# A change to a kernel

A Trainium2 kernel in raw Bass. Each change is traced through the code before it is run; then its result is given, and at the end why.

## The inputs

From the reference program:

~~~python
D_MODEL = 1024
BATCH = 1
SEQ = 1024
DEPTH = 2
GRID_W = 64
CTX_LEN = 256
N_MIXERS = 3
EPS = 1e-6
N_MOD = 6
N_HEADS = 16
HEAD_DIM = D_MODEL // N_HEADS
N_KV_HEADS = 4
Q_GROUP = N_HEADS // N_KV_HEADS
Q_BLOCK = 128
ROPE_THETA = 10000.0
POOL_WINDOWS = (2, 4, 8, 16)
N_POOL_GROUPS = len(POOL_WINDOWS)
POOL_GROUP_DIM = D_MODEL // N_POOL_GROUPS
SGU_CHUNK = 128
SGU_WIDTH = D_MODEL
SGU_GROUPS = 8
SGU_GROUP_DIM = SGU_WIDTH // SGU_GROUPS
FFN_HIDDEN = 2816
CONV_WIDTH = 3
kernel_name = "hybrid_interleaved_diffusion_trunk"
_drawn_inputs = setup_inputs
def setup_inputs(seed: int = 0) -> dict:
    key = jax.random.key(seed)
    ks = iter(jax.random.split(key, 32))
    D, F = D_MODEL, FFN_HIDDEN
    n_a = len(range(0, DEPTH, N_MIXERS))
    n_b = len(range(1, DEPTH, N_MIXERS))
    n_c = len(range(2, DEPTH, N_MIXERS))
    nrm = lambda shape, s: jax.random.normal(next(ks), shape, jnp.float32) * s
    gain = lambda shape: 1.0 + nrm(shape, 0.02)
    qkv_w = (N_HEADS + 2 * N_KV_HEADS) * HEAD_DIM
    return {
        "x": nrm((BATCH, SEQ, D), 1.0),
        "c": nrm((BATCH, D), 1.0),
        "ctx": nrm((BATCH, CTX_LEN, D), 1.0),
        "c_ctx": nrm((D,), 1.0),
        "ada_w": nrm((DEPTH, D, N_MOD * D), 0.5 * D ** -0.5),
        "ada_b": nrm((DEPTH, N_MOD * D), 0.02),
        "norm_w": gain((DEPTH, 2, D)),
        "attn_wqkv": nrm((n_a, D, qkv_w), D ** -0.5),
        "attn_q_gain": gain((n_a, HEAD_DIM)),
        "attn_k_gain": gain((n_a, HEAD_DIM)),
        "attn_wo": nrm((n_a, N_HEADS * HEAD_DIM, D), (N_HEADS * HEAD_DIM) ** -0.5),
        "pool_w": nrm((n_b, N_POOL_GROUPS, POOL_GROUP_DIM, POOL_GROUP_DIM), POOL_GROUP_DIM ** -0.5),
        "pool_b": nrm((n_b, D), 0.02),
        "pool_scale": 1.0 + nrm((n_b, D), 0.1),
        "sgu_w_in": nrm((n_c, D, 2 * SGU_WIDTH), D ** -0.5),
        "sgu_v_gain": gain((n_c, SGU_WIDTH)),
        "sgu_w_s": nrm((n_c, SGU_GROUPS, SGU_CHUNK, SGU_CHUNK), SGU_CHUNK ** -0.5),
        "sgu_b_s": 1.0 + nrm((n_c, SGU_GROUPS, SGU_CHUNK), 0.1),
        "sgu_w_out": nrm((n_c, SGU_WIDTH, D), SGU_WIDTH ** -0.5),
        "ffn_w_up": nrm((DEPTH, D, 2 * F), D ** -0.5),
        "ffn_conv_w": nrm((DEPTH, CONV_WIDTH, 2 * F), CONV_WIDTH ** -0.5),
        "ffn_conv_b": nrm((DEPTH, 2 * F), 0.02),
        "ffn_w_down": nrm((DEPTH, F, D), F ** -0.5),
        "final_norm": gain((D,)),
    }
def setup_inputs(seed=0):
    import zlib
    import numpy as np
    out = dict(_drawn_inputs(seed))
    spreads = {}
    factors = {'ctx': 8.0,
     'c_ctx': 2.861,
     'norm_w': 5.513,
     'attn_q_gain': 8.0,
     'attn_k_gain': 8.0,
     'pool_b': 64.0,
     'ffn_conv_b': 6.916,
     'final_norm': 8.16}
    for name, (base, spread) in spreads.items():
        noise = np.random.default_rng([zlib.crc32(name.encode()), seed]).standard_normal(out[name].shape)
        drawn = base * np.exp(spread * noise) if base else spread * noise
        out[name] = __import__('jax').numpy.asarray(drawn.astype(out[name].dtype))
    for name, factor in factors.items():
        out[name] = (out[name] * factor).astype(out[name].dtype)
    return out
~~~

## The kernel

This version passes the check below. Parts that the changes do not touch are left out, as marked.

~~~python
import concourse.bass as bass
from concourse import mybir
from contextlib import ExitStack
def hybrid_trunk(nc, x, c, ctx, c_ctx, ada_w, ada_b, norm_w, wqkv, q_gain, k_gain, wo,
                 pool_w, pool_b, pool_scale, w_up, conv_w, conv_b, w_down, final_norm,
                 rope_cos, rope_sin, pool_edge, out):
    fp32 = mybir.dt.float32
    fp32r = mybir.dt.float32r
    ALU = mybir.AluOpType
    ACT = mybir.ActivationFunctionType
    AX = mybir.AxisListType
    P = 128
    NT, D = x.shape[1], x.shape[2]
    NC = ctx.shape[1]
    TT, CT, FT = NT // P, NC // P, D // P
    KT = TT + CT
    NK = KT * P
    HD = q_gain.shape[1]
    NH = wo.shape[1] // HD
    NKV = (wqkv.shape[2] // HD - NH) // 2
    GQ = NH // NKV
    HALF = 512
    FH = w_down.shape[1]
    HT = FH // P
    NI = HT // 2
    UC = 256
    MT = 6 * FT
    NU = 6 * D // UC
    EPS = 1e-6
    SCALE = float(HD) ** -0.5
    WINDOWS = (2, 4, 8, 16)
    PAD = WINDOWS[-1] // 2
    VW = 2 * HD + 2
    U_K, U_V, U_Q, U_WO = 0, 1, 2, 6
    NQU = NH * HD // UC
    NWO = D // UC
    U_F0 = U_WO + NWO
    U_POOL = U_F0 + 3 * NI
    U_F1 = U_POOL + 1
    KB = 1024
    base = (nc.sbuf_base + 63) // 64 * 64
    es = ExitStack()
    with es:
        def at(name, shape, off, dt=fp32):
            return nc.alloc_sbuf_tensor_at(name, shape, dt, offset=base + int(off))
        def sem(name):
            return es.enter_context(nc.semaphore(name))
        h_hi = at("h_hi", [P, FT, NT], 0, fp32r)
        h_lo = at("h_lo", [P, FT, NT], 32 * KB, fp32r)
        junk = at("junk", [P, D], 0)
        qa = [at(f"qa{i}", [P, NT], 4 * KB * i, fp32r) for i in range(2)]
        qb = [at(f"qb{i}", [P, NT], (8 + 4 * i) * KB, fp32r) for i in range(2)]
        ka = [at(f"ka{i}", [P, NK], (16 + 5 * i) * KB, fp32r) for i in range(2)]
        kb = [at(f"kb{i}", [P, NK], (26 + 5 * i) * KB, fp32r) for i in range(2)]
        p_hi = [at(f"p_hi{i}", [P, 2 * HALF], (36 + 4 * i) * KB, fp32r) for i in range(3)]
        p_lo = [at(f"p_lo{i}", [P, 2 * HALF], (48 + 4 * i) * KB, fp32r) for i in range(3)]
        o_t = [at(f"o_t{i}", [P, HALF], (60 + 2 * i) * KB) for i in range(2)]
        raw = [at("raw0", [P, FT * UC], 64 * KB), at("raw1", [P, FT * UC], 72 * KB),
               at("raw2", [P, FT * UC], 80 * KB)]
        ada_e = [at(f"ada_e{u}", [P, FT, UC], (4 + 8 * u) * KB) for u in range(7)]
        ada_raw = [at("ada_raw0", [P, FT, UC], 80 * KB), at("ada_raw1", [P, FT, UC], 88 * KB)]
        y_val = [at(f"y_val{j}", [P, NT], (88 + 4 * j) * KB) for j in range(2)]
        w_hi = [at(f"w_hi{i}", [P, FT * UC], (96 + 16 * i) * KB, fp32r) for i in range(3)]
        w_lo = [at(f"w_lo{i}", [P, FT * UC], (104 + 16 * i) * KB, fp32r) for i in range(3)]
        x_tok = at("x_tok", [P, TT, D], 128 * KB)
        q_tok = at("q_tok", [P, TT, D], 128 * KB)
        ch_hi = at("ch_hi", [P, FT, NC], 128 * KB, fp32r)
        ch_lo = at("ch_lo", [P, FT, NC], 136 * KB, fp32r)
        xT = at("xT", [P, FT, NT], 144 * KB)
        k_tok = at("k_tok", [P, KT, NKV * HD], 160 * KB)
        c_tok = at("c_tok", [P, CT, D], 160 * KB)
        v_hl = at("v_hl", [P, KT, NKV, VW], 170 * KB, fp32r)
        rows = at("rows", [P, 4, P], 170 * KB)
        cosT = at("cosT", [P, TT, HD], 172 * KB)
        sinT = at("sinT", [P, TT, HD], 174 * KB)
        gains = at("gains", [P, 2, HD], 176 * KB)
        x_re = [at("x_re0", [P, TT // 2, D], 80 * KB), at("x_re1", [P, TT // 2, D], 176 * KB)]
        t_buf = [at(f"t_buf{i}", [P, NT], (176 + 4 * i) * KB) for i in range(4)]
        y_gate = [at(f"y_gate{j}", [P, NT], (176 + 4 * j) * KB) for j in range(2)]
        g_hi = at("g_hi", [P, 2, NT], 184 * KB, fp32r)
        g_lo = at("g_lo", [P, 2, NT], 192 * KB, fp32r)
        g2_hi = at("g2_hi", [P, 2, NT], 112 * KB, fp32r)
        g2_lo = at("g2_lo", [P, 2, NT], 120 * KB, fp32r)
        PW = NT + 2 * PAD
        hp_d = [at(f"hp_d{i}", [P, PW], 184 * KB + i * 4 * PW) for i in range(2)]
        win_d = [at(f"win_d{i}", [P, PW], 184 * KB + (i + 2) * 4 * PW) for i in range(2)]
        hp_p = [at(f"hp_p{i}", [P, PW], 128 * KB + i * 4 * PW) for i in range(2)]
        win_p = [at("win_p0", [P, NT], 88 * KB), at("win_p1", [P, PW], 128 * KB + 8 * PW)]
        sq_a = [at(f"sq_a{i}", [P, NT], (128 + 4 * i) * KB) for i in range(4)]
        sq_b = [at("sq_b0", [P, NT], 92 * KB), at("sq_b1", [P, NT], 201 * KB)]
        sq_y = y_val + y_gate
        SQ = [sq_a, sq_y, sq_b, sq_y]
        S_BANK = [4, 0, 4, 0]
        o_sb = [at(f"o_sb{i}", [P, D], (4 * i) * KB) for i in range(4)]
        fn_bc = at("fn_bc", [P, D], 201 * KB)
        tabs = [at(f"tab{i}", [P, TT, HD], (191 + 2 * i) * KB) for i in range(4)]
        p32 = [at(f"p32_{i}", [P, 2 * HALF], (191 + 4 * i) * KB) for i in range(2)]
        acc = [at(f"acc{i}", [P, UC], (199 + i) * KB) for i in range(2)]
        id_r = at("id_r", [P, P], 199 * KB, fp32r)
        s1 = at("s1", [P, HALF], 201 * KB)
        s2 = at("s2", [P, HALF], 203 * KB)
        acc_x = [at(f"acc_x{i}", [P, UC], (112 + i) * KB) for i in range(4)]
        acc_c = [at(f"acc_c{i}", [P, UC], (116 + i) * KB) for i in range(4)]
        acc_w = acc + [at(f"acc_w{i}", [P, UC], (201 + i) * KB) for i in range(4)]
        acc_f = [at(f"acc_f{z}", [P, UC], (201 + z) * KB) for z in range(2)]
        t0 = [s1, s2]
        off = [205 * KB]
        def small(name, cols, dt=fp32):
            t = at(name, [P, cols], off[0], dt)
            off[0] += (4 * cols + 31) // 32 * 32
            return t
        NCONV = 4 * 2 * HT
        cst = small("cst", 2 * MT + 7 * FT + NCONV)
        C_NW, C_PB, C_PS, C_FN, C_CV = 2 * MT, 2 * MT + 4 * FT, 2 * MT + 5 * FT, 2 * MT + 6 * FT, 2 * MT + 7 * FT
        CV_W = [C_CV, C_CV + 2 * HT, C_CV + 4 * HT]
        CV_B = C_CV + 6 * HT
        ident = small("ident", P)
        one = small("one", 1)
        eps = small("eps", 1)
        mod = [small("mod0", MT), small("mod1", MT)]
        modc = small("modc", 2 * FT)
# ... lines 122 to 126 left out
        ss = small("ss", KT)
        std = small("std", KT)
        rstd = small("rstd", KT)
        mx = [at(f"mx{i}", [P, 3 * TT], 199.5 * KB + 96 * i) for i in range(2)]
        mxr = at("mxr", [P, TT], 199.5 * KB + 192)
        mneg = [at(f"mneg{i}", [P, TT], 199.5 * KB + 224 + 32 * i, fp32r) for i in range(2)]
# ... lines 133 to 140 left out
        x_in = [sem("x_in0"), sem("x_in1")]; ctx_in = sem("ctx_in"); conv1_in = sem("conv1_in")
# ... lines 142 to 151 left out
        x_sq = sem("x_sq"); x_rstd = sem("x_rstd"); x_scaled = sem("x_scaled")
# ... lines 153 to 163 left out
        xr_ps = sem("xr_ps"); xr_out = sem("xr_out"); wo_ps = sem("wo_ps"); wo_out = sem("wo_out")
        sq_ready = sem("sq_ready"); sq_added = sem("sq_added"); sq_used = sem("sq_used"); ss_std = sem("ss_std"); ss_rstd = sem("ss_rstd")
        bc_ready = sem("bc_ready"); nt_ready = sem("nt_ready"); n_hi = sem("n_hi"); n_lo = sem("n_lo"); n_lo_p = sem("n_lo_p")
        up_ps = sem("up_ps"); y_ready = sem("y_ready"); cv_half = sem("cv_half"); cv_done = sem("cv_done")
        silu_ready = sem("silu_ready"); g_ready = sem("g_ready"); g_hi_ready = sem("g_hi_ready"); g_lo_ready = sem("g_lo_ready")
        dn_ps = sem("dn_ps"); dn_out = sem("dn_out")
        hp_ready = sem("hp_ready"); pooled = sem("pooled"); pooled_p = sem("pooled_p"); pmstep = sem("pmstep"); nl_step = sem("nl_step"); pmdstep = sem("pmdstep")
        pad_ready = sem("pad_ready"); pl_ps = sem("pl_ps"); pl_t = sem("pl_t"); pl_out = sem("pl_out")
        fin_ps = sem("fin_ps"); fin_out = sem("fin_out")
        NP_ = TT // 2
        BLKS = [(U_K, p) for p in range(NP_ + 1)] + [(U_V, p) for p in range(NP_ + 1)] \
            + [(U_Q + u, p) for u in range(NQU) for p in range(NP_)]
        KQ = [b for b, (u, _) in enumerate(BLKS) if u != U_V]
        VB = [b for b, (u, _) in enumerate(BLKS) if u == U_V]
        EARLY = 2 * D // UC
        NQA = D // UC * 2
        U_WA = EARLY + NQA
        U_FA = 2 * NU - 2 * (NI - 1)
        NWA = U_FA - U_WA
        NA1 = U_FA - NU
        ADA_AT = {6 + 13 * i // 7: EARLY + i for i in range(NQA)}
        NG = NWO * 4
        POOL_ADA = range(EARLY, U_WA + 4, 2)
        DVE_ADA = [u for u in range(EARLY, U_FA) if u not in POOL_ADA]
        NE = EARLY // 2
        U_BOTH = EARLY - 3
        BEFORE = {acc_dve: NE + 1, acc_pool: NE - 1}
        ada_e = ada_e + [ada_raw[1]]
        WO_ADA = {g: [u] for g, u in zip((0, 2, 3, 4, 5, 6, 7, 8, 9, 10), [u for u in DVE_ADA if u >= U_WA])}
        def acc_of(u):
            sem_, units = (acc_pool, POOL_ADA) if u in POOL_ADA else (acc_dve, DVE_ADA)
            return sem_, BEFORE[sem_] + len([v for v in units if v <= u])
        def acc_at(u):
            if u < U_WA:
                return acc[u % 2], (u - 2 if u >= EARLY + 2 else None)
            k = u - U_WA
            return acc_w[k % 6], (u - 6 if k >= 6 else None)
        SLOT = [u % 2 for u in range(U_F0)] + ([0, 1] + [0, 2, 1] * (NI - 1) + [0]) + [1] + ([0, 1] + [0, 2, 1] * (NI - 1) + [0])
        NUNITS = len(SLOT)
        def nth(u):
            same = [v for v in range(u + 1) if SLOT[v] == SLOT[u]]
            return len(same), (same[-2] if len(same) > 1 else None)
        def cols_of(w, c0):
            return w[:, c0:c0 + UC].rearrange("(t p) n -> p t n", p=P)
        def unit_src(u):
            if u == U_K:
                return cols_of(wqkv[0], NH * HD)
            if u == U_V:
                return cols_of(wqkv[0], (NH + NKV) * HD)
            if u < U_WO:
                return cols_of(wqkv[0], (u - U_Q) * UC)
            if u < U_F0:
                return cols_of(wo[0], (u - U_WO) * UC)
            if u == U_POOL:
                return pool_w[0].rearrange("g (t p) e -> p (g t) e", p=P)
        def used(u):
            if u < U_WO:
                return blk, max(b for b, (v, _) in enumerate(BLKS) if v == u) + 1
            if u < U_F0:
                return wo_ps, 4 * (u - U_WO + 1)
            if u == U_POOL:
                return pl_ps, 2 * FT
            l, v = (0, u - U_F0) if u < U_POOL else (1, u - U_F1)
            if v >= 3 * NI - 2:
                return dn_ps, 2 * FT * NI * (l + 1)
            i, kind = (0, 2 * v) if v < 2 else ((v + 1) // 3, (v + 1) % 3)
            assert kind != 1
# ... lines 231 to 236 stand in the diff
        NPA = NE - 1 + len(POOL_ADA)
        R2 = [0, 3 * (NI - 1)]
        def raw3(s):
            return raw[s][:, :].rearrange("p (t n) -> p t n", n=UC)
        def hl(s):
            return (w_hi[s][:, :].rearrange("p (t n) -> p t n", n=UC),
                    w_lo[s][:, :].rearrange("p (t n) -> p t n", n=UC))
        def hl_down(s):
            return (w_hi[s][:, :].rearrange("p (t n) -> p t n", n=D),
                    w_lo[s][:, :].rearrange("p (t n) -> p t n", n=D))
        def heads(t):
            return t.rearrange("p a (h d) -> p a h d", d=HD)
        NS = KT
        HS = NS // 2
        NM = 3 * TT
        ROW = TURN_K = NS - 3
        TURN_Q = NS - 2
        LC = 560
        def pieces(s):
            h, e = divmod(s, NS)
            g, k = (h + 1, e + 1) if e < ROW else (h + 2, 0)
            return g, ([3 * k + i for i in range(3)] if g < NH and (e < ROW or e == NS - 1) else [])
        def new_k(s):
            h, e = divmod(s, NS)
            return (h + 2) // GQ if e == TURN_K and h + 2 < NH and (h + 2) % GQ == 0 else None
        HF = FT // 2
        MIX_IN = [f for i in range(HF) for f in (i, HF + i)]
        MIX_OUT = [f for i in range(0, HF, 2) for f in (i, i + 1, HF + i, HF + i + 1)]
        FB = [U_F0, U_F1]
        def new_q(s):
            h, e = divmod(s, NS)
            if e == TURN_Q and h + 2 < NH:
                return h + 2, (h + 2) % GQ != 0
            return None, False
        block = es.enter_context(nc.Block())
        def mix_tiles(e, win, hp, f0, step, done, lo_done, between=()):
            n = [0]
            def link(ins):
                n[0] += 1
                ins.then_inc(step, 1)
                e.wait_ge(step, n[0])
            def lo(i):
                e.wait_ge(n_hi, FT + 2 * i + (1 if f0 == 0 else 2))
                e.tensor_tensor(h_lo[:, f0 + i, :], hp[i % 2][:, PAD:PAD + NT],
                                h_hi[:, f0 + i, :].bitcast(fp32), ALU.subtract).then_inc(lo_done, 1)
            e.wait_ge(dn_out, 2 * FT * NI)
            for t in hp:
                e.memset(t[:, 0:PAD], 0.0).then_inc(pad_ready, 1)
                e.memset(t[:, PAD + NT:PW], 0.0).then_inc(pad_ready, 1)
            for i in range(HF):
                for work in (between[i] if between else ()):
                    work()
                h = hp[i % 2]
                g = (f0 + i) * len(WINDOWS) // FT
                W = WINDOWS[g]
                o0 = PAD if win is win_d else 0
                at0 = [o0, PAD]
                e.wait_ge(hp_ready, 2 * i + (1 if f0 == 0 else 2))
                if i == 0:
                    e.wait_ge(pad_ready, 8)
                else:
                    e.wait_ge(done, i)
                m = W // 2 - 1
                for lev in range(g + 1):
                    r = 2 ** max(lev - 1, 0)
                    if lev > 0:
                        m -= r
# ... lines 304 to 326 left out
        def _(sp):
# ... lines 328 to 372 left out
            def load_down(l, row, n_wait, n_ada=None):
# ... lines 374 to 376 left out
                sp.dma_start(raw[2][:, :].rearrange("p (t n) -> p t n", n=D),
# ... lines 378 to 390 left out
            for l in range(2):
# ... lines 392 to 413 left out
                sp.dma_start(raw[0][:, :].rearrange("p (t n) -> p t n", n=D),
# ... lines 415 to 419 left out
            for t in range(TT):
                sp.wait_ge(fin_out, t + 1)
                sp.dma_start(out[0, t * P:(t + 1) * P, :], o_sb[t % 4][:, :]).then_inc(out_done[t % 4], 16)
            for o in out_done:
                sp.wait_ge(o, 16 * TT // 4)
        @block.gpsimd
        def _(pool):
# ... lines 427 to 495 left out
                pool.tensor_tensor(p_lo[s % 3][:, LC:], p32[s % 2][:, LC:], p_hi[s % 3][:, LC:].bitcast(fp32),
                                   ALU.subtract).then_inc(plo2_ready, 1)
            for u in [v for v in POOL_ADA if v >= U_WA]:
                ada(u)
                if u in SPLIT_WO:
                    split_next(SPLIT_WO[u])
            split_next(U_WO + 3); split_next(U_F0); split_next(U_F0 + 1)
            def ada_ffn(i, z):
                pool.wait_ge(raw_in[2], i * 48 + (16 * z - 16))
                if z == 0:
                    pool.wait_ge(adaf_out, i)
                pool.sem_inc(unit_here, 1)
                base_ = chain[0]
                m = [0]
                def inc(ins, t):
                    m[0] += 1
                    ins.then_inc(pstep, 1)
                    if t == FT - 1:
                        pool.wait_ge(pstep, i * (2 * PER_UNIT) + ((z - 2) * PER_UNIT + m[0] + base_))
                weigh(raw3(2), 0, acc_f[z], lambda ins: inc(ins, FT - 1), inc).then_inc(acc_pool, 1)
                assert m[0] == PER_UNIT
            def norm_lo(k):
                S_ = mod[k // 2]
                for f in range(1, FT, 2):
                    pool.wait_ge(n_hi, k * FT + f + 1)
                    pool.tensor_scalar(t_buf[f % 4][:, :], t_buf[f % 4][:, :], S_[:, 3 * FT + f:3 * FT + f + 1], 1.0,
                                       ALU.add, ALU.mult).then_inc(nl_step, 1)
                    pool.wait_ge(nl_step, k // 2 * HF + f // 2 + 1)
                    pool.tensor_tensor(h_lo[:, f, :], t_buf[f % 4][:, :], h_hi[:, f, :].bitcast(fp32), ALU.subtract
                                       ).then_inc(n_lo_p, 1)
            for l in range(2):
                b = FB[l]
                if l == 1:
                    split_next(U_POOL)
                    mix_tiles(pool, win_p, hp_p, 0, pmstep, pooled_p, n_lo_p)
                    split_next(U_F1)
                    split_next(U_F1 + 1)
                norm_lo(2 * l)
                nv, ng = nth(b)[0], nth(b + 1)[0]
                nr = 3 if l == 0 else 1
                ub = 4 * NI * l
                def splits(i):
                    split_unit(0, i * 16 + 16 * nv, (up_ps, i * 4 + (ub - 2)), i * 3 + (b - 1))
                    split_unit(2, i * (16 * nr) + 16 * (R2[l] + 1 - nr), (up_ps, i * 4 + (ub - 1)), i * 3 + b)
                    if l == 0 and not isinstance(i, int):
                        ada_ffn(i, 0); ada_ffn(i, 1)
                    split_unit(1, i * 16 + 16 * ng, (up_ps, i * 4 + ub), i * 3 + (b + 1))
                with pool.Fori(1, NI - 1) as i:
                    splits(i)
                splits(NI - 1)
                if l == 0:
                    ada_ffn(NI - 1, 0); ada_ffn(NI - 1, 1)
                split_unit(0, 16 * (nv + NI), (up_ps, NI * 4 + ub - 2), NI * 3 + b - 1)
        @block.scalar
        def _(act):
            act.dma_start(cvec[:, 0:FT], c[0].rearrange("(p t) -> p t", t=FT)).then_inc(c_in, 16)
            act.dma_start(cvec[:, FT:2 * FT], c_ctx.rearrange("(p t) -> p t", t=FT)).then_inc(c_in, 16)
            for j, src in enumerate([ada_b.rearrange("l (j p) -> (l j) p", p=P)]):
                act.dma_start(rows[0:2 * MT, 0, :], src).then_inc(rows_in, 16)
            act.dma_start(rows[0:4 * FT, 1, :], norm_w.rearrange("l k (j p) -> (l k j) p", p=P)).then_inc(rows_in, 16)
            for n_, v in enumerate((pool_b[0], pool_scale[0], final_norm)):
                act.dma_start(rows[(4 + n_) * FT:(5 + n_) * FT, 1, :], v.rearrange("(j p) -> j p", p=P)).then_inc(rows_in, 16)
            cw0 = conv_w[0].rearrange("k (j p) -> (k j) p", p=P)
            cb0 = conv_b[0].rearrange("(j p) -> j p", p=P)
            act.dma_start(rows[0:4 * HT, 2, :], cw0[0:4 * HT, :]).then_inc(rows_in, 16)
            act.dma_start(rows[0:2 * HT, 3, :], cw0[4 * HT:6 * HT, :]).then_inc(rows_in, 16)
            act.dma_start(rows[2 * HT:4 * HT, 3, :], cb0).then_inc(rows_in, 16)
            for hf in range(2):
# ... lines 564 to 570 stand in the diff
            act.dma_start(sinT[:, :, :], rope_sin.rearrange("(t p) d -> p t d", p=P)).then_inc(rope_in, 16)
            act.wait_ge(c_in, 32)
# ... lines 573 to 593 stand in the diff
                if n_ >= 2:
                    act.wait_ge(h_split, n_ - 1)
                A_, S_ = (nA[0], mod[0]) if part < 2 else (nA[1], modc)
                act.activation(t0[n_ % 2][:, 0:w], ps[:, 4 + n_ % 3, 0:w], ACT.Identity,
                               bias=S_[:, f:f + 1], scale=A_[:, f:f + 1]).then_inc(t_ready, 1)
            def k_copy(j):
                act.wait_ge(kT_ready, j + 1)
                if j >= 2:
                    act.wait_ge(s_ps, 2 * NS * (j - 1) * GQ)
                act.activation(ka[j % 2][0:HD, :], wide(5, 3)[0:HD, 0:NK], ACT.Copy).then_inc(k_hi_ready, 1)
                act.wait_ge(k_hi_ready, 2 * j + 1)
                act.activation(kb[j % 2][0:HD, :], ka[j % 2][0:HD, :].bitcast(fp32), ACT.Copy).then_inc(k_hi_ready, 1)
            kq, vb = 0, 0
            for b, (u, p) in enumerate(BLKS):
                act.wait_ge(blk, b + 1)
                if b == len(BLKS) - 1:
                    k_copy(0)
                src = ps[:, b % 4, :].rearrange("p (a n) -> p a n", a=2)
                if u == U_V:
                    if vb == 0:
                        act.wait_ge(roped, kq)
                    act.activation(v_hl[:, 2 * p:2 * p + 2, :, 0:HD], heads(src), ACT.Copy).then_inc(v_hi_ready, 1)
                    vb += 1
                    continue
                dst = k_tok[:, 2 * p:2 * p + 2, :] if u == U_K else q_tok[:, 2 * p:2 * p + 2, (u - U_Q) * UC:(u - U_Q + 1) * UC]
                act.activation(dst, src, ACT.Copy).then_inc(astep, 1)
                if kq >= 1:
                    act.wait_ge(roped, kq)
                else:
                    act.wait_ge(h_split, 3 * FT)
                act.activation(s1[:, :], ps[:, b % 4, :], ACT.Square).then_inc(kq_out, 1)
                act.wait_ge(ssq_ready, kq + 1)
                act.activation(std[:, 0:8], ss[:, 0:8], ACT.Sqrt, bias=eps[:, :], scale=1.0 / HD).then_inc(kq_std, 1)
                kq += 1
            def q_copy(h):
                act.wait_ge(qT_ready, h + 1)
                if h >= 2:
                    act.wait_ge(s_ps, 2 * NS * (h - 1))
                act.activation(qa[h % 2][0:HD, :], wide(6)[0:HD, :], ACT.Copy).then_inc(q_hi_ready, 1)
                act.wait_ge(q_hi_ready, 2 * h + 1)
                act.activation(qa[h % 2][HD:2 * HD, :], qa[h % 2][0:HD, :].bitcast(fp32), ACT.Copy).then_inc(q_hi_ready, 1)
            def mrow(h):
                act.wait_ge(mrow_ps, h + 1)
                act.activation(qb[h % 2][HD:HD + 1, :], wide(6)[0:1, :], ACT.Copy).then_inc(mrow_ready, 1)
            def exps(s):
                act.wait_ge(s_ps, 2 * s + 2)
                if s >= 2:
                    act.wait_ge(plo_ready, s - 1)
                    act.wait_ge(plo2_ready, s - 1)
                b = 2 * (s % 2)
                act.activation(p32[s % 2][:, :], wide(b), ACT.Exp, scale=SCALE).then_inc(p_ready, 1)
            def o_copy(n_):
                act.wait_ge(pv_step, (n_ + 1) * (KT // 2))
                if n_ >= 2:
                    act.wait_ge(o_turned, n_ - 1)
                act.activation(o_t[n_ % 2][0:HD + 1, :], ps[0:HD + 1, 4, :], ACT.Copy).then_inc(o_copied, 1)
            q_copy(0)
            act.activation(std[:, 8:9], eps[:, :], ACT.Exp)
            mrow(0)
            act.wait_ge(roped, len(KQ))
            exps(0); exps(1)
            q_copy(1)
            for s in range(NH * NS):
                h, e = divmod(s, NS)
                if s % HS == 0 and s > 0:
                    o_copy(s // HS - 1)
                if s > 0 and new_k(s - 1) is not None:
                    k_copy(new_k(s - 1))
# ... lines 662 to 670 left out
            for n_ in range(2 * FT):
                f, hf = n_ // 2, n_ % 2
                act.wait_ge(oT_ps, n_ + 1)
                act.activation(h_hi[:, f, hf * HALF:(hf + 1) * HALF], ps[:, n_ % 4, :], ACT.Copy).then_inc(oT_hi, 1)
            for n_ in range(2 * FT):
                f, hf = n_ % FT, n_ // FT
                act.wait_ge(xr_ps, n_ + 1)
                act.activation(xT[:, f, hf * HALF:(hf + 1) * HALF], ps[:, 4 + n_ % 2, :], ACT.Copy).then_inc(xr_out, 1)
            def square(k, m):
# ... lines 680 to 683 left out
                act.activation(SQ[k][(m - 1) % R + 1 if m else 0][:, :], xT[:, f, :], ACT.Square).then_inc(sq_ready, 1)
            def norm_std(k):
                act.wait_ge(sq_used, k + 1)
                act.activation(std[:, 0:TT], ps[:, S_BANK[k], 0:TT], ACT.Sqrt, bias=eps[:, :], scale=1.0 / D).then_inc(ss_std, 1)
            def norm_hi(k, S_, c0):
                for f in range(FT):
                    act.wait_ge(nt_ready, k * FT + f + 1)
                    act.activation(h_hi[:, f, :], t_buf[f % 4][:, :], ACT.Identity,
                                   bias=S_[:, c0 + f:c0 + f + 1]).then_inc(n_hi, 1)
            def ffn(l):
                ub, hb, db = 4 * NI * l, 2 * NI * l, 16 * NI * l
                def y(j, gate, i):
# ... lines 696 to 704 left out
                    act.activation(t[:, :], wide(2 * j), ACT.Identity,
                                   bias=cst[:, bass.ds(i * 2 + (CV_B + q), 1)],
                                   scale=cst[:, bass.ds(i * 2 + (CV_W[1] + q), 1)]).then_inc(y_ready, 1)
                def step(i, hi=g_hi):
# ... lines 709 to 715 left out
                    for j in range(2):
# ... lines 717 to 719 left out
                        act.activation(hi[:, j, :], y_gate[j][:, :], ACT.Copy).then_inc(g_hi_ready, 1)
# ... lines 721 to 744 left out
            def mix_in(m):
# ... lines 746 to 749 left out
                act.activation((hp_p, hp_d)[m % 2][m // 2 % 2][:, PAD:PAD + NT], t_buf[m % 2][:, :], ACT.Identity,
                               bias=mod[1][:, f:f + 1]).then_inc(hp_ready, 1)
# ... lines 752 to 754 left out
            for m in range(FT):
                act.wait_ge((pooled_p, pooled)[m % 2], m // 2 + 1)
                act.activation(h_hi[:, MIX_IN[m], :], (hp_p, hp_d)[m % 2][m // 2 % 2][:, PAD:PAD + NT], ACT.Copy).then_inc(n_hi, 1)
                if m % 2 and m + 4 <= FT:
                    mix_in(m + 3); mix_in(m + 4)
            for n_ in range(2 * FT):
# ... lines 761 to 764 left out
                    act.wait_ge(pl_out, n_ - 1)
                act.activation(t_buf[n_ % 2][:, 0:HALF], ps[:, n_ % 4, :], ACT.Identity,
                               bias=gb[:, f:f + 1], scale=gs[:, f:f + 1]).then_inc(pl_t, 1)
                if n_ % 2 and m >= 1:
                    act.wait_ge(pl_out, 2 * m)
                    square(2, m - 1)
            act.wait_ge(pl_out, 2 * FT)
            square(2, FT - 1)
            norm_std(2)
            norm_hi(2, mod[1], 3 * FT)
            act.dma_start(fn_bc[:, :], final_norm.rearrange("(a n) -> a n", a=1).to_broadcast((P, D))).then_inc(fn_in, 16)
            act.wait_ge(n_lo, 3 * HF)
            act.wait_ge(n_lo_p, 3 * HF)
            ffn(1)
            for f in range(FT):
                act.wait_ge(dn_out, 16 * (2 * NI - 1) + 2 * f + 2)
                square(3, f)
            norm_std(3)
        @block.vector
        def _(dve):
            chain = [0]
            def link(ins):
                chain[0] += 1
                ins.then_inc(vstep, 1)
                dve.wait_ge(vstep, chain[0])
            dve.memset(one[:, :], 1.0).then_inc(cst_init, 1)
            dve.memset(eps[:, :], EPS).then_inc(cst_init, 1)
            dve.wait_ge(rows_t, 1)
            dve.tensor_copy(cst[:, :], ps[:, 6, 0:2 * MT + 7 * FT + NCONV]).then_inc(cst_ready, 1)
            def ada(u, c0=0):
                if u < EARLY:
                    dve.wait_ge(adae_in[u], 16)
                else:
                    dve.wait_ge(ada_in[u % 2], 16 * ((u - EARLY) // 2 + 1))
                if u == 1:
                    dve.wait_ge(csil_ready, 1)
                if u >= EARLY and acc_at(u)[1] is not None:
                    dve.wait_ge(ada_sum, acc_at(u)[1] + 1)
                dst = (acc_c if c0 else acc_x)[u // 2] if u < EARLY else acc_at(u)[0]
                src = ada_e[u] if u < EARLY else ada_raw[u % 2]
                for t in range(FT):
                    w, s_ = src[:, t, :], csil[:, c0 + t:c0 + t + 1]
                    if t == 0:
                        ins = dve.tensor_scalar(dst[:, :], w, s_, None, ALU.mult)
                    else:
                        ins = dve.scalar_tensor_tensor(out=dst[:, :], in0=w, scalar=s_, in1=dst[:, :],
                                                       op0=ALU.mult, op1=ALU.add)
                    if t < FT - 1:
                        link(ins)
                ins.then_inc(acc_dve, 1)
            def norm_gain(dst, w0, scale):
                return dve.scalar_tensor_tensor(out=dst[:, :], in0=scale, scalar=1.0,
                                                in1=cst[:, C_NW + w0 * FT:C_NW + (w0 + 1) * FT],
                                                op0=ALU.add, op1=ALU.mult)
            def rotary_tables():
                dve.wait_ge(gain_in, 32)
                dve.wait_ge(rope_in, 32)
                for n_ in range(2):
                    g = gains[:, n_:n_ + 1, :]
                    dve.tensor_tensor(tabs[2 * n_][:, :, :], cosT[:, :, :], g.to_broadcast((P, TT, HD)), ALU.mult)
                    for r in range(2):
                        for s_ in range(2):
                            o0, i0 = 32 * r + 16 * s_, 32 * r + 16 * (1 - s_)
                            ins = dve.tensor_tensor(tabs[2 * n_ + 1][:, :, o0:o0 + 16], sinT[:, :, o0:o0 + 16],
                                                    gains[:, n_:n_ + 1, i0:i0 + 16].to_broadcast((P, TT, 16)), ALU.mult)
                ins.then_inc(tab_ready, 1)
            for u in range(1, EARLY, 2):
                ada(u)
# ... lines 833 to 840 stand in the diff
            link(dve.tensor_tensor(mod[0][:, 0:2 * FT], ps[:, 7, 0:2 * FT], cst[:, 0:2 * FT], ALU.add))
            norm_gain(nA[0], 0, mod[0][:, FT:2 * FT]).then_inc(mod_ready, 1)
            for n_ in range(3 * FT):
                f, part = n_ % FT, n_ // FT
# ... lines 845 to 850 stand in the diff
                    norm_gain(nA[1], 0, modc[:, FT:2 * FT]).then_inc(mod_ready, 1)
                dve.wait_ge(t_ready, n_ + 1)
                if n_ == 0:
                    dve.wait_ge(acc_pool, NE - 2)
                if n_ == 2 * FT:
                    dve.wait_ge(xt_ready, 2 * FT)
                link(dve.tensor_copy(hi, t0[n_ % 2][:, 0:w]))
                dve.tensor_tensor(lo, t0[n_ % 2][:, 0:w], hi.bitcast(fp32), ALU.subtract).then_inc(h_split, 1)
            def k_lo(j):
                dve.wait_ge(k_hi_ready, 2 * j + 1)
                dve.tensor_tensor(ka[j % 2][HD:2 * HD, :], wide(5, 3)[0:HD, 0:NK],
                                  ka[j % 2][0:HD, :].bitcast(fp32), ALU.subtract).then_inc(k_lo_ready, 1)
            dve.wait_ge(tab_ready, 1)
            kq, vb = 0, 0
            for b, (u, p) in enumerate(BLKS):
                if b == MOD_AT:
                    dve.wait_ge(ada_sum, U_WA)
                    dve.tensor_tensor(mod[0][:, 2 * FT:2 * U_WA], ps[:, 7, 2 * FT:2 * U_WA], cst[:, 2 * FT:2 * U_WA], ALU.add
                                      ).then_inc(mod_ready, 1)
                if b == len(BLKS) - 1:
                    k_lo(0)
                if u == U_V:
                    if vb == 0:
                        dve.wait_ge(roped, kq)
                        dve.memset(v_hl[:, :, :, HD:HD + 2].bitcast(fp32), 1.0)
                    dve.wait_ge(v_hi_ready, vb + 1)
                    dve.tensor_tensor(v_hl[:, 2 * p:2 * p + 2, :, HD + 2:VW],
                                      heads(ps[:, b % 4, :].rearrange("p (a n) -> p a n", a=2)),
                                      v_hl[:, 2 * p:2 * p + 2, :, 0:HD].bitcast(fp32), ALU.subtract).then_inc(v_out, 1)
                    vb += 1
                else:
                    dst = k_tok[:, 2 * p:2 * p + 2, :] if u == U_K else q_tok[:, 2 * p:2 * p + 2, (u - U_Q) * UC:(u - U_Q + 1) * UC]
                    s1h = s1[:, :].rearrange("p (a d) -> p a d", d=HD)
                    dve.wait_ge(kq_out, kq + 1)
                    dve.tensor_reduce(ss[:, 0:8], s1h, AX.X, ALU.add).then_inc(ssq_ready, 1)
                    dve.wait_ge(kq_std, kq + 1)
                    link(dve.reciprocal(rstd[:, 0:8], std[:, 0:8]))
                    dh = heads(dst)
                    link(dve.tensor_tensor(dh, dh, rstd[:, 0:8].rearrange("p (a h o) -> p a h o", a=2, o=1)
                                           .to_broadcast((P, 2, 4, HD)), ALU.mult))
                    if u == U_K and p == NP_:
                        dve.tensor_tensor(dst.rearrange("p a (h d) -> p (a h) d", d=HD),
                                          dst.rearrange("p a (h d) -> p (a h) d", d=HD),
                                          gains[:, 1:2, :].to_broadcast((P, 8, HD)), ALU.mult).then_inc(roped, 1)
                    else:
                        cos, sin = (tabs[2], tabs[3]) if u == U_K else (tabs[0], tabs[1])
                        s1q = s1[:, :].rearrange("p (a h d) -> p a h d", a=2, d=HD)
                        dve.tensor_tensor(s1q, dh, cos[:, 2 * p:2 * p + 2, :].rearrange("p a (o d) -> p a o d", o=1)
                                          .to_broadcast((P, 2, 4, HD)), ALU.mult)
                        for a in range(2):
                            for s_ in range(2):
                                sv = s2[:, a * 256:(a + 1) * 256].rearrange("p (h r s i) -> p h r s i", h=4, r=2, s=2)
                                dv = dst[:, a, :].rearrange("p (h r s i) -> p h r s i", h=4, r=2, s=2)
                                tv = sin[:, 2 * p + a, :].rearrange("p (o r s i) -> p o r s i", o=1, r=2, s=2)
                                ins = dve.tensor_tensor(sv[:, :, :, s_, :], dv[:, :, :, 1 - s_, :],
                                                        tv[:, :, :, s_, :].to_broadcast((P, 4, 2, 16)), ALU.mult)
                        link(ins)
                        dve.tensor_tensor(dst, s1[:, :].rearrange("p (a n) -> p a n", a=2),
                                          s2[:, :].rearrange("p (a n) -> p a n", a=2), ALU.add).then_inc(roped, 1)
                    kq += 1
                if ADA_AT.get(b) in DVE_ADA:
                    ada(ADA_AT[b])
            dve.wait_ge(id_ready, 2)
            dve.tensor_copy(id_r[:, :], ident[:, :]).then_inc(id_ready, 1)
            def q_lo(h):
                dve.wait_ge(q_hi_ready, 2 * h + 1)
                dve.tensor_tensor(qb[h % 2][0:HD, :], wide(6)[0:HD, :],
                                  qa[h % 2][0:HD, :].bitcast(fp32), ALU.subtract).then_inc(q_lo_ready, 1)
# ... lines 919 to 924 left out
            def neg_max(h):
# ... lines 926 to 928 left out
                else:
                    dve.wait_ge(mx0_red, TT)
# ... lines 931 to 935 left out
            def o_norm(n_):
# ... lines 937 to 939 left out
                link(dve.reciprocal(rden[:, :].rearrange("p (t o) -> p t o", o=1), src[:, :, HD:HD + 1]))
# ... lines 941 to 944 left out
            for t in range(TT):
# ... lines 946 to 1002 left out
            def norm_rstd(k):
                dve.wait_ge(ss_std, k + 1)
                dve.reciprocal(rstd[:, 0:TT], std[:, 0:TT]).then_inc(ss_rstd, 1)
# ... lines 1006 to 1126 left out
            for t in range(TT):
# ... lines 1128 to 1132 left out
                dve.scalar_tensor_tensor(out=o_sb[t % 4][:, :], in0=wide(2 + 2 * (t % 3)), scalar=rstd[:, t:t + 1],
                                         in1=fn_bc[:, :], op0=ALU.mult, op1=ALU.mult).then_inc(fin_out, 1)
        @block.tensor
        def _(pe):
# ... lines 1137 to 1176 left out
            def turn_x(n_):
# ... lines 1178 to 1180 left out
                if n_ % FT == 0:
                    pe.wait_ge(x_scaled, TT // 2 * (part + 1) if part < 2 else KT)
                if n_ >= 3:
                    pe.wait_ge(t_ready, n_ - 2)
                for t in range(TT // 2 if part < 2 else CT):
                    src = x_tok[:, part * TT // 2 + t, f * P:(f + 1) * P] if part < 2 else c_tok[:, t, f * P:(f + 1) * P]
# ... lines 1187 to 1221 left out
            def turn_k(j):
                for t in range(KT):
                    mm = pe.transpose(wide(5, 3)[0:HD, t * P:(t + 1) * P], k_tok[:, t, j * HD:(j + 1) * HD], ident[:, :])
                mm.then_inc(kT_ready, 1)
            def turn_q(h):
                for t in range(TT):
# ... lines 1228 to 1241 left out
            def max_row(h):
                pe.wait_ge(mneg_ready, h + 1)
                for t in range(TT):
                    mm = pe.matmul(wide(6)[0:1, t * P:(t + 1) * P], mneg[h % 2][:, t:t + 1], id_r[:, :], start=True, stop=True)
                mm.then_inc(mrow_ps, 1)
            def scores(s, a):
# ... lines 1248 to 1256 left out
                A_, B_ = ka[h // GQ % 2], kb[h // GQ % 2]
# ... lines 1258 to 1298 left out
            for t in range(TT):
# ... lines 1300 to 1308 left out
            pe.wait_ge(mx0_red, TT)
# ... lines 1310 to 1347 left out
            def norm_sum(k):
                pe.wait_ge(sq_added, (k + 1) * (FT - 1))
                for t in range(TT):
# ... lines 1351 to 1392 left out
            def norm_spread(k):
                pe.wait_ge(ss_rstd, k + 1)
                for t in range(TT):
                    mm = pe.matmul(wide(6)[:, t * P:(t + 1) * P], rstd[:, t:t + 1].to_broadcast((P, P)), ident[:, :],
# ... lines 1397 to 1489 left out
            for t in range(TT):
# ... lines 1491 to 1495 left out
_INS = ["x", "c", "ctx", "c_ctx", "ada_w", "ada_b", "norm_w", "attn_wqkv", "attn_q_gain", "attn_k_gain", "attn_wo",
# ... lines 1497 to 1530 left out
~~~

## The check

Each version is built for the chip and then run in the instruction-level simulator with its race detector on. The run must end, and the outputs must be finite and agree with the reference within bounds. A version can fail by a data race, a semaphore race, a deadlock, NaN or inf, wrong values, a read of memory that it has not written, or a refusal by the build. The simulator fills memory that was never written with NaN and refuses most reads of bytes that still belong to an earlier tile.

## Change 1, to the kernel above

~~~diff
--- before.py
+++ after.py
@@ -231,6 +231,7 @@
             return up_ps, 4 * NI * l + 4 * i + kind + 2
         TURN_AT = {0: range(FT + 3, 2 * FT), 1: range(2 * FT, 2 * FT + 3), 2: range(2 * FT + 3, 3 * FT)}
         MOD_AT = max(ADA_AT) + 4
+        CTX_AT = FT + 3
         MODC_AT = 2 * FT
         SPLIT_AT = {EARLY: 2, EARLY + 2: 3, EARLY + 4: 4, EARLY + 6: 5}
         SPLIT_WO = {U_WA + 2: U_WO + 2}
@@ -564,7 +565,6 @@
                 act.dma_start(x_tok[:, hf * TT // 2:(hf + 1) * TT // 2, :],
                               x[0, hf * NT // 2:(hf + 1) * NT // 2, :].rearrange("(t p) n -> p t n", p=P)
                               ).then_inc(x_in[hf], 16)
-            act.dma_start(c_tok[:, :, :], ctx[0].rearrange("(t p) n -> p t n", p=P)).then_inc(ctx_in, 16)
             act.dma_start(gains[:, 0, :], q_gain.to_broadcast((P, HD))).then_inc(gain_in, 16)
             act.dma_start(gains[:, 1, :], k_gain.to_broadcast((P, HD))).then_inc(gain_in, 16)
             act.dma_start(cosT[:, :, :], rope_cos.rearrange("(t p) d -> p t d", p=P)).then_inc(rope_in, 16)
@@ -573,21 +573,26 @@
             act.activation(csil[:, :], cvec[:, :], ACT.Silu).then_inc(csil_ready, 1)
             def tok(t):
                 return x_tok[:, t, :] if t < TT else c_tok[:, t - TT, :]
+            def norm_rows(t0_, t1, k):
+                for t in range(t0_, t1):
+                    if t % (TT // 2) == 0:
+                        act.wait_ge(x_in[t * 2 // TT] if t < TT else ctx_in, 16)
+                    if t >= 1:
+                        act.wait_ge(x_sq, t + k)
+                    act.activation(junk[:, :], tok(t), ACT.Square, accum_out=ss[:, t:t + 1]).then_inc(x_sq, 1)
+                act.wait_ge(x_sq, t1 + k)
+                act.activation(std[:, t0_:t1], ss[:, t0_:t1], ACT.Sqrt, bias=eps[:, :], scale=1.0 / D).then_inc(x_sq, 1)
+                act.wait_ge(x_rstd, k + 1)
+                for t in range(t0_, t1):
+                    act.activation(tok(t), tok(t), ACT.Copy, scale=rstd[:, t:t + 1]).then_inc(x_scaled, 1)
             act.wait_ge(cst_init, 2)
-            for t in range(KT):
-                if t % (TT // 2) == 0:
-                    act.wait_ge(x_in[t * 2 // TT] if t < TT else ctx_in, 16)
-                if t >= 1:
-                    act.wait_ge(x_sq, t)
-                act.activation(junk[:, :], tok(t), ACT.Square, accum_out=ss[:, t:t + 1]).then_inc(x_sq, 1)
-            act.wait_ge(x_sq, KT)
-            act.activation(std[:, :], ss[:, :], ACT.Sqrt, bias=eps[:, :], scale=1.0 / D).then_inc(x_sq, 1)
-            act.wait_ge(x_rstd, 1)
-            for t in range(KT):
-                act.activation(tok(t), tok(t), ACT.Copy, scale=rstd[:, t:t + 1]).then_inc(x_scaled, 1)
+            norm_rows(0, TT, 0)
+            act.dma_start(c_tok[:, :, :], ctx[0].rearrange("(t p) n -> p t n", p=P)).then_inc(ctx_in, 16)
             for n_ in range(3 * FT):
                 f, part = n_ % FT, n_ // FT
                 w = HALF if part < 2 else NC
+                if n_ == CTX_AT:
+                    norm_rows(TT, KT, 1)
                 if n_ % (2 * FT) == 0:
                     act.wait_ge(mod_ready, part // 2 + 1)
                 act.wait_ge(xt_ready, n_ + 1)
@@ -833,8 +838,8 @@
                 if u == U_BOTH:
                     ada(u, FT)
                 if u == 3:
-                    dve.wait_ge(x_sq, KT + 1)
-                    dve.reciprocal(rstd[:, :], std[:, :]).then_inc(x_rstd, 1)
+                    dve.wait_ge(x_sq, TT + 1)
+                    dve.reciprocal(rstd[:, 0:TT], std[:, 0:TT]).then_inc(x_rstd, 1)
                     rotary_tables()
             dve.wait_ge(ada_sum, EARLY)
             dve.wait_ge(cst_ready, 1)
@@ -845,6 +850,9 @@
                 w = HALF if part < 2 else NC
                 hi = h_hi[:, f, part * HALF:part * HALF + w] if part < 2 else ch_hi[:, f, :]
                 lo = h_lo[:, f, part * HALF:part * HALF + w] if part < 2 else ch_lo[:, f, :]
+                if n_ == CTX_AT:
+                    dve.wait_ge(x_sq, KT + 2)
+                    dve.reciprocal(rstd[:, TT:KT], std[:, TT:KT]).then_inc(x_rstd, 1)
                 if n_ == MODC_AT:
                     dve.wait_ge(adac_sum, 1)
                     link(dve.tensor_tensor(modc[:, :], ps[:, 7, MT:MT + 2 * FT], cst[:, 0:2 * FT], ALU.add))
~~~

### Trace

1. The hunks in order:
 - `CTX_AT = FT + 3` is new and equals 11.
 - The ScalarE queue's `c_tok` load (160–168 KB, semaphore `ctx_in`) leaves its early place.
 - The `KT` loop of Square, Sqrt and scale becomes `norm_rows(t0_, t1, k)`. It is called as `(0, TT, 0)` before the turns, then the `c_tok` load is issued, then as `(TT, KT, 1)` at `n_ == 11`. It touches `junk`, `ss`, `std`, `rstd`, `x_sq`, `x_rstd`, `x_scaled`.
 - VectorE's reciprocal at `u == 3` covers only `0:TT`, with wait `TT + 1`.
 - VectorE gains a second reciprocal on `TT:KT` at `n_ == 11`, with wait `KT + 2`.

2. Sizes: NT = 1024, D = 1024, NC = 256, so TT = 8, CT = 2, KT = 10, FT = 8. The turn loop has 24 trips: part 0 is n_ 0–7, part 1 is 8–15, part 2 is 16–23.

3. Semaphore counts. First call: t = 0 waits `x_in[0]`, and t = 1..7 wait `x_sq` 1..7; after eight squares the value is 8. `wait_ge(x_sq, 8)` passes and Sqrt makes it 9. VectorE waits `TT + 1` = 9, and `x_rstd` becomes 1; the queue waits k + 1 = 1. `x_scaled` reaches 8. Second call: t = 8 has 8 % 4 == 0, so it waits `ctx_in` 16, then `x_sq` 9; t = 9 waits 10. The value is 11; `t1 + k` = 11 passes and Sqrt makes 12. VectorE waits `KT + 2` = 12, and `x_rstd` is 2. `x_scaled` ends at 10 = KT, which `turn_x(16)` needs. All values agree.

4. Do the two queues block each other at 11? VectorE enters trip 11 after trip 10, which needs `t_ready` 11; ScalarE has issued trips 0–10 by then. ScalarE's trip 10 needs `h_split` 9, which VectorE's trip 8 supplies. TensorE's `turn_x(11)` asks `t_ready` 9, and `turn_x(16)` asks `x_scaled` 10, produced without trip 16. No cycle appears among these lines.

5. Is the later `c_tok` load safe? Its bytes, 160–168 KB, are shared with `xT` and `k_tok`. `k_tok` is written by ScalarE in the block loop, after all 24 trips. ScalarE's last trip has waited `xt_ready` 24, so TensorE's turns have read `c_tok` by then. `xT` comes much later. `ctx_in` is waited for before the first read. On names: `tok(t)` for t ≥ 8 gives `c_tok[:, t - 8, :]`, written by that load. This place is clean.

6. `std` and `rstd` are sliced: columns 0–7 first, 8–9 second. Each reciprocal waits for its Sqrt and each scale waits for `x_rstd`. The later `std[:, 0:8]` and `rstd[:, 0:8]` uses come after. The operands are SBUF columns of the same kinds as before, so nothing new in legality.

7. The moved Squares also write `junk[:, :]`. What lives there at trip 11? `junk = at("junk", [P, D], 0)` covers bytes 0 to 4096 of each partition. `h_hi = at("h_hi", [P, FT, NT], 0, fp32r)` begins at the same byte, and one f row is 1024 × 4 = 4096 bytes. So `junk` is exactly `h_hi[:, 0, :]`. In the old order all ten Squares ran before trip 0, so VectorE's first `h_hi` write followed them through `t_ready`.

8. In the new order, VectorE's trip 0 writes `h_hi[:, 0, 0:512]` and trip 8 writes `h_hi[:, 0, 512:1024]`, through `dve.tensor_copy(hi, ...)`. Then trip 11 on ScalarE puts squares of context rows into all 1024 columns. Is that write ordered after VectorE's? Trip 10 waited `act.wait_ge(h_split, n_ - 1)`, 9, which trip 8's subtraction signals, and the subtraction reads `hi` after its copy. So VectorE versus ScalarE is ordered, and the overwrite is certain. No trip after 8 rewrites f = 0 of `h_hi`: trips 9–15 fill f = 1..7 and part 2 goes to `ch_hi`. The first row of the split activations therefore holds context squares when blocks read it, while `h_lo[:, 0, :]` still has the remainder of the proper value.

9. Is the overwrite also ordered against TensorE's reads? `TURN_AT = {0: range(FT + 3, 2 * FT), ...}` ties turns 11–15 to block 0, so turns 0–10 precede block 0. Block 0 is `(U_K, 0)`, token pair 0, columns 0–255, which part 0 alone fills. Its operands include f = 0 of `h_hi`. ScalarE's waits before the Squares are `xt_ready` 11 (turn 10), `h_split` 9, `x_sq` and `ctx_in`. None of them is a signal from block 0's matmuls, such as `blk`; the first `act.wait_ge(blk, ...)` stands after the 24 trips. So the write cannot be placed after block 0's read.

10. Can it be placed before the read? The reverse order would need TensorE to have waited on something after the Squares, for instance `turn_x(14)`, which asks `t_ready` 12. The TensorE lines that place turns 11–15 relative to block 0's matmuls, and their `h_split` wait, are left out. Grouping turns 11–15 under block 0 rather than ahead of it suggests they run among or after that block's matmuls, in which case the f = 0 read is unordered with the Squares. The Trainium skill's overview states that engines run in parallel and synchronise only through semaphores, so nothing else closes the gap.

11. PSUM in the new code: `norm_rows` touches none, and the VectorE reciprocal touches none. No bank conflict arises from the move.

12. Weighing: the counts, the load and the slices hold. The fault is `junk` over `h_hi[:, 0, :]`. The overwritten values are certain and finite, so on a chip wrong projections would follow in any case. Under the race detector, ScalarE's write against TensorE's read of block 0 is expected to be met first, provided the unseen turns stand among or after that block's matmuls; otherwise the failure would show as a refused read of the bytes that `junk` last wrote. The forecast is a data race.

Verdict before the run: it fails with a data race (chance of passing: 3 in 100).

### Result

The version failed with a data race.

~~~text
RaceCondition: Single-core race (core 0)
WRITE(junk_51) without proper synchronization with prior op READ(h_hi_49) which is PE instruction #122, but this WRITE is only synchronized with PE instructions through #120.
Prior Instruction I-6671 :  PE Matmult out=[dt.float32@ps_set:[[4096, 128], [1, 256]]] in=[dt.float32r@w_lo0_85_set:[[2048, 128], [1, 256]], dt.float32r@h_hi_49_set:[[8192, 128], [1, 128]]] start_tensor_calc=False stop_tensor_calc=False tile_size=(128, 128) tile_position=(0, 0) 
Current Instruction I-1849 : ACT Activation wait:S[x_sq]>=9 out=[dt.float32@junk_51_set:[[1024, 128], [1, 1024]], dt.float32@ss_172_set+8:[[10, 128], [1, 1]]] in=[dt.float32@c_tok_94_set:[[2048, 128], [1, 1024]], 0, 1, 0] func=ActivationFunctionType.Square  update:S[x_sq]++1
~~~

## Trying a fix

Steps 7 to 10 found it: the WRITE of `junk_51`, waiting `x_sq>=9`, is unordered with PE matmul #122's READ of `h_hi_49`, being synchronized only through #120. Waiting would leave step 8's overwrite, so `junk` needs 4 KB outside `h_hi`: 180–184 KB, before `v_hl` is filled.

~~~diff
--- before.py
+++ after.py
@@ -48,5 +48,5 @@
         h_hi = at("h_hi", [P, FT, NT], 0, fp32r)
         h_lo = at("h_lo", [P, FT, NT], 32 * KB, fp32r)
-        junk = at("junk", [P, D], 0)
+        junk = at("junk", [P, D], 180 * KB)
         qa = [at(f"qa{i}", [P, NT], 4 * KB * i, fp32r) for i in range(2)]
         qb = [at(f"qb{i}", [P, NT], (8 + 4 * i) * KB, fp32r) for i in range(2)]
~~~

At 180–184 KB `junk` misses `h_hi`, `c_tok`, `gains` (ending at 176.5 KB) and `tabs` (from 191 KB). The printed tensors there, such as `v_hl` and `t_buf`, are written later; VectorE's memset of `v_hl` follows the Squares through `t_ready`. Counts stay as traced. The remaining risk is a left-out early user of those bytes, or an ordering fault among the left-out TensorE lines that the first race hid; both seem unlikely. Chance of passing: 88 in 100.

The patched version passed the check.

The pass shows that `junk` at 180–184 KB races with nothing in the check and that the check found no further ordering fault behind the first; the patched version was not run on a chip. The patch cures the fault: it takes `junk` off the bytes of `h_hi`, adds no wait and keeps the whole change. The new place still shares its bytes with `v_hl`, `t_buf[1]`, `y_gate[1]` and `x_re[1]`, so it is safe only because they are filled later. That no left-out line uses those bytes early was a guess at unseen code, and only the simulator's pass supports it.

## Why change 1 failed

The rule comes from the code and the message: a scratch write must be ordered either before the other buffer's value is written to those bytes or after the last read of that value. The two moved Squares at trip 11 met neither condition. A wait on block 0 alone would quiet the reported pair only, because later blocks read the same row.

A chip would be harmed (not run): no printed line rewrites the row before the blocks read it. The Trainium skill's overview says engines synchronise only through semaphores.

The trace in hindsight. The forecast was right, and by the real cause. Step 7 decided it by matching `junk` with `h_hi[:, 0, :]`; steps 8 and 9 supplied the lasting overwrite and the missing wait on block 0's matmuls. The counts of step 3 and the waits of step 4 hold when recounted.

Step 10 rested on left-out TensorE lines and guessed the placement of turns 11–15. The message settles what mattered there: the matmul's read of `h_hi` is unordered with the Square. The wrong values of steps 8 and 12 were not reached by the failing run; the patched version does not have that overwrite, since `junk` no longer lies on `h_hi`.

To carry over. When a change moves work to another moment, list its scratch outputs as well as its results by byte range, and check whether another buffer at those bytes can be live at the new moment.
